# A change to a kernel

A Trainium2 kernel in Tile for eight cores. Each change is traced through the code before it is run; then its result is given, and at the end why.

## The inputs

From the reference program:

~~~python
D_MODEL = 1024
BATCH = 1
SEQ = 4096
DEPTH = 1
N_META = 16
LRU_WIDTH = 1024
LRU_HEADS = 8
LRU_BLOCK = LRU_WIDTH // LRU_HEADS
CONV_WIDTH = 4
LRU_C = 8.0
RET_HEADS = 8
RET_QK_DIM = 64
RET_V_DIM = 128
RET_QK_WIDTH = RET_HEADS * RET_QK_DIM
RET_WIDTH = RET_HEADS * RET_V_DIM
CHUNK = 128
ROPE_BASE = 10000.0
MIX_WIDTH = LRU_WIDTH + RET_WIDTH
SPLIT_SIZES = (LRU_WIDTH, LRU_WIDTH, RET_QK_WIDTH, RET_QK_WIDTH, RET_WIDTH, RET_WIDTH)
IN_WIDTH = sum(SPLIT_SIZES)
EPS = 1e-6
kernel_name = 'hymba_style_rglru_retention_hybrid'
_first_inputs = setup_float32
_narrow_inputs = setup_float32
~~~

The reference program's inputs, by name, type and shape, before any split over the cores:

~~~text
x: bfloat16 [1, 4096, 1024]
meta_tokens: bfloat16 [16, 1024]
norm_gain: bfloat16 [1, 1024]
w_in: bfloat16 [1, 1024, 5120]
conv_w: bfloat16 [1, 4, 1024]
conv_b: bfloat16 [1, 1024]
w_rg: bfloat16 [1, 8, 128, 128]
b_rg: bfloat16 [1, 1024]
w_ig: bfloat16 [1, 8, 128, 128]
b_ig: bfloat16 [1, 1024]
lru_lambda: bfloat16 [1, 1024]
ret_norm_gain: bfloat16 [1, 1024]
w_out: bfloat16 [1, 2048, 1024]
final_norm_gain: bfloat16 [1024]
~~~

## The kernel

This version passes the check below. Parts that the changes do not touch are left out, as marked.

~~~python
import numpy as np
import ml_dtypes
import concourse.bass as bass
import concourse.tile as tile
from concourse import mybir
from concourse.kernels.custom_comms.operand import get_peer_info
from concourse.libnrt import PhysicalAddress, logical_to_physical_core_id
F32 = mybir.dt.float32
BF = mybir.dt.bfloat16
ACT = mybir.ActivationFunctionType
ALU = mybir.AluOpType
GROUPS = [list(range(8))]
NT = 528
PRE = 16
EPS = 1e-6
SET_EXP = "exp_and_others"
SET_LN = "natural_log_exp_and_others"
SET_SQRT = "sqrt_and_others"
SET_SILU = "silu_and_others"
C_LX, C_LG, C_Q, C_K, C_V, C_RG = 0, 1024, 2048, 2560, 3072, 4096
def input_shard_spec():
    return {}
def _tables():
    h = np.arange(8, dtype=np.float64)
    logg = np.log1p(-np.exp2(-5.0 - h))
    p = np.arange(128)
# ... lines 27 to 41 stand in the diff
    for r in range(8):
        pos = (512 * r + np.arange(NT)).astype(np.float32)
        ang = (pos[:, None] * inv[None, :]).astype(np.float32).astype(np.float64)
        f = p % 32
        sgn = np.where((p % 64) < 32, -1.0, 1.0)
# ... lines 47 to 72 stand in the diff
    return PhysicalAddress.from_phys(
        logical_to_physical_core_id(base, arm.node_id_4), node_id=arm.node_id_4
    )
def kernel(tc: tile.TileContext, ins: dict, outs: list) -> None:
    nc = tc.nc
    PE, DVE, SC, PL, SP = nc.tensor, nc.vector, nc.scalar, nc.gpsimd, nc.sync
    out = outs[0]
    x, meta, w_in, w_out = ins["x"], ins["meta_tokens"], ins["w_in"], ins["w_out"]
    tb, tcs, tf = _tables()
    d_cb = nc.inline_tensor(tb, name="tab_b")
    d_cs = nc.inline_tensor(tcs, name="tab_cs")
    d_cf = nc.inline_tensor(tf, name="tab_f")
    from contextlib import ExitStack
    with ExitStack() as es:
        cst = es.enter_context(tc.sbuf_pool(name="cst", bufs=1))
        wp = es.enter_context(tc.sbuf_pool(name="wp", bufs=6))
        big = es.enter_context(tc.sbuf_pool(name="big", bufs=1))
        drp = es.enter_context(tc.tile_pool(name="drp", bufs=1, space=bass.MemoryType.DRAM))
        ps1 = es.enter_context(ExitStack())
        psA = ps1.enter_context(tc.psum_pool(name="psA", bufs=2))
# ... lines 93 to 125 stand in the diff
                    in_=x[0, bass.ds(pid * 512 + c * 128, n * 128), :].rearrange("(c p) d -> p c d", p=128),
                )
            load_x(0, 1)
            load_x(1, 1)
# ... lines 130 to 148 stand in the diff
            for e in range(2):
                for hf in range(2):
                    t = wp.tile([128, 8, 512], BF, name=f"wo{e}{hf}", tag="w")
                    SP.dma_start(
                        out=t[:],
                        in_=w_out[0, e * 1024 : (e + 1) * 1024, hf * 512 : (hf + 1) * 512].rearrange(
                            "(k p) c -> p k c", p=128
                        ),
# ... lines 157 to 164 stand in the diff
            ss = st.tile([128, 5], F32, name="ss")
            rs = st.tile([128, 5], F32, name="rs")
            def sumsq(c, eng):
                src, n = (xs[:, c], 128) if c < 4 else (xpre[:], 16)
                junk = st.tile([128, 1024], BF, name=f"junk{eng}")
                if eng == 0:
                    SC.activation(junk[:n], src, ACT.Square, accum_out=ss[:n, c : c + 1])
                else:
                    DVE.scalar_tensor_tensor(
                        junk[:n], src, 1.0, src, ALU.mult, ALU.mult, accum_out=ss[:n, c : c + 1]
                    )
            def rstd(c0, c1, n):
                SC.activation(rs[:n, c0:c1], ss[:n, c0:c1], ACT.Ln, scale=1.0 / 1024, bias=EPS)
                SC.activation(rs[:n, c0:c1], rs[:n, c0:c1], ACT.Exp, scale=-0.5)
            def norm_t(c):
                src, n = (xs[:, c], 128) if c < 4 else (xpre[:], 16)
                xn = st.tile([128, 1024], BF, name="xn", tag="xn", bufs=2)
                DVE.tensor_scalar(xn[:n], src, rs[:n, c : c + 1], None, ALU.mult)
# ... lines 183 to 188 stand in the diff
                    uT[:, 0:nk, c0 : c0 + n],
                    tp[:, 0:nk, 0:n],
                    gain[:, 0:nk].unsqueeze(2).to_broadcast([128, nk, n]),
                    ALU.mult,
                )
                for k in range(nk, 8):
                    SC.activation(uT[:, k, c0 : c0 + n], tp[:, k, 0:n], ACT.Copy, scale=gain[:, k : k + 1])
            with tc.manual_schedule(engines={mybir.EngineType.Activation}):
# ... lines 197 to 204 stand in the diff
                DVE.scalar_tensor_tensor(xpre[:], mt[:], flg[:16], xpre[:], ALU.mult, ALU.add)
                norm_t(0)
                norm_t(1)
                sumsq(3, 1)
                sumsq(4, 0)
                rstd(2, 4, 128)
                rstd(4, 5, 16)
# ... lines 212 to 218 stand in the diff
                al, e1, ln1, w1 = [sp1[:, n, :] for n in range(4)]
                DVE.tensor_scalar(al, lam, -1.0, None, ALU.mult)
                DVE.tensor_tensor(al, al, lam, ALU.max)
                SC.activation(e1, al, ACT.Exp, scale=-1.0)
                SC.activation(ln1, e1, ACT.Ln, bias=1.0)
                DVE.tensor_scalar(w1, e1, 1.0, -1.0, ALU.add, ALU.add)
                DVE.tensor_scalar(w1, w1, 1e-30, None, ALU.add)
                DVE.tensor_scalar(ln1, ln1, 1e-30, None, ALU.add)
                DVE.reciprocal(w1, w1)
                DVE.tensor_tensor(ln1, ln1, w1, ALU.mult)
                DVE.tensor_tensor(ln1, ln1, e1, ALU.mult)
                DVE.tensor_scalar(al, lam, -1.0, 0.0, ALU.mult, ALU.max)
                DVE.tensor_tensor(ln1, ln1, al, ALU.add)
# ... lines 232 to 263 stand in the diff
                return t.rearrange("p (a n) -> p a n", a=2)
            def proj2(w, j):
                ps = psA.tile([128, 2, 512], F32, name="ps2", tag="A")
                for k in range(8):
                    for a in range(2):
                        PE.matmul(
                            ps[:, a, 0:264],
                            w[:, k, j * 128 : (j + 1) * 128],
                            uT[:, k, a * 264 : (a + 1) * 264],
                            start=k == 0,
                            stop=k == 7,
                        )
                return ps[:, :, 0:264]
            def lru_front(j):
                ps = proj2(w_lx[j // 4], j % 4)
# ... lines 279 to 291 stand in the diff
                    ps = psA.tile([128, 2, 512], F32, name="ps2", tag="A")
                    for a in range(2):
                        PE.matmul(
                            ps[:, a, 0:264],
                            wg[:, g, j, :],
                            xc[j][:, a * 264 : (a + 1) * 264],
                            start=True,
                            stop=True,
                        )
                    gp.append(ps[:, :, 0:264])
                tr = lp.tile([128, NT], F32, name="tr", tag="tr", bufs=2)
                SC.activation(
                    half2(tr[:]), gp[0], ACT.Tanh, bias=hb[:, 0, j : j + 1], scale=0.5, accum_out=sums[:, j : j + 1]
                )
                SC.activation(half2(ti[j][:]), gp[1], ACT.Tanh, bias=hb[:, 1, j : j + 1], scale=0.5)
                SC.activation(a_t[j][:], tr[:], ACT.Exp, bias=nc4[:, j : j + 1], scale=nc4[:, j : j + 1])
                a2 = lp.tile([128, NT], F32, name="asq", tag="asq", bufs=2)
                PL.tensor_tensor(a2[:], a_t[j][:], a_t[j][:], ALU.mult)
                tl = lp.tile([128, NT], F32, name="tl", tag="tl", bufs=2)
                SC.activation(tl[:], tr[:], ACT.Tanh, bias=c4[:, j : j + 1], scale=c4[:, j : j + 1])
                DVE.tensor_reduce(spre[:, j : j + 1], tr[:, 0:PRE], mybir.AxisListType.X, ALU.add)
                DVE.scalar_tensor_tensor(b2[j][:], a2[:], 1.0, tl[:], ALU.add, ALU.mult)
                DVE.scalar_tensor_tensor(ti[j][:], ti[j][:], 1.0, xc[j][:], ALU.add, ALU.mult)
                PL.tensor_scalar(ti[j][:, 0:PRE], ti[j][:, 0:PRE], flg, None, ALU.mult)
            def rope(t, c0, n):
                for b in range(4):
                    s = b ^ 1
# ... lines 319 to 327 stand in the diff
            def v_proj(c):
                for a in range(2):
                    ps = psB.tile([128, 512], F32, name="psv1", tag="B")
                    for k in range(8):
                        PE.matmul(
                            ps[:],
                            uT[:, k, PRE + c * 128 : PRE + (c + 1) * 128],
                            w_v[a][:, k, :],
                            start=k == 0,
                            stop=k == 7,
                        )
                    SC.activation(vv[c][:, a * 512 : (a + 1) * 512], ps[:], ACT.Copy)
            def v_meta():
                psm = psB.tile([128, 8, 16], F32, name="psm", tag="B")
                for h in range(8):
                    for k in range(8):
                        PE.matmul(
                            psm[:, h, :],
                            w_v[h // 4][:, k, (h % 4) * 128 : (h % 4 + 1) * 128],
                            uT[:, k, 0:PRE],
# ... lines 348 to 350 left out
                vmT = lp.tile([128, 8, 16], BF, name="vmT")
                DVE.tensor_copy(vmT[:], psm[:])
                psv = psB.tile([16, 8, 128], BF, name="psv", tag="B")
                for h in range(8):
                    PE.transpose(psv[:, h, :], vmT[:, h, :], ident[:])
                SC.activation(vm[:], psv[:].rearrange("p h e -> p (h e)"), ACT.Copy)
            def k_tok(c):
                n = 128 if c < 4 else 16
                c0 = PRE + c * 128 if c < 4 else 0
                pk = psB.tile([128, 4, 128], BF, name="pk", tag="B")
# ... lines 361 to 537 stand in the diff
                        pS[:, hh, j, :],
                        kT[hh * 64 : hh * 64 + 64, j, PRE + c * 128 : PRE + (c + 1) * 128],
                        qT[hh * 64 : hh * 64 + 64, j, c * 128 : (c + 1) * 128],
                        start=True,
                        stop=True,
                    )
# ... lines 544 to 554 stand in the diff
                        pO[:, hh, j, :],
                        sm[:, hh, j, :],
                        vv[c][:, h * 128 : (h + 1) * 128],
                        start=j == 0,
                        stop=False,
                        skip_group_check=True,
                    )
                for h in range(8):
                    j, hh = h // 2, h % 2
# ... lines 564 to 570 stand in the diff
                    )
                bs = op.tile([128, 8, 6], F32, name="bs")
                mv = op.tile([128, 8, 2], F32, name="mv")
                rsd = op.tile([128, 2, 8], F32, name="rsd")
                for h in range(8):
# ... lines 576 to 582 stand in the diff
                for h in range(8):
                    if h % 4:
                        SC.activation(
                            on[:, h, :],
                            pO[:, h % 2, h // 2, :],
                            ACT.Identity,
                            scale=rsd[:, 0, h : h + 1],
                            bias=rsd[:, 1, h : h + 1],
                        )
                    else:
                        DVE.tensor_scalar(
                            on[:, h, :],
                            pO[:, h % 2, h // 2, :],
                            rsd[:, 0, h : h + 1],
                            rsd[:, 1, h : h + 1],
                            ALU.mult,
                            ALU.add,
# ... lines 600 to 626 stand in the diff
                        PE.matmul(
# ... lines 628 to 634 stand in the diff
                SC.activation(sq[:, 3:4], sq[:, 3:4], ACT.Exp, scale=-0.5)
                for a in range(2):
                    DVE.scalar_tensor_tensor(of[:, a], hr[:, a], sq[:, 3:4], fg2[:, a], ALU.mult, ALU.mult)
                send(c, of)
            def send(c, of):
                rows = out[0].rearrange("(r n p) f -> r n p f", r=8, n=4)[:, c]
                for arm in tc.SwitchCoreId([mybir.EngineType.Pool, mybir.EngineType.SP], n=256):
                    rank = arm.logical % 8
                    if rank:
                        peer = get_peer_info(arm.pa, _peer0(arm))
                        cc.remote_dma(
                            gath[c][rank],
                            of[:].rearrange("p a n -> p (a n)"),
                            remote_sem=cc.sems[c],
                            pid=peer.peer_pid,
                            routing_id=peer.peer_routing_id,
                            dma_engine_mask=_first8(peer.peer_dma_mask),
                        )
                    else:
                        cc.wait_entry_barrier(synchronizes=[gath[c][:]])
# ... lines 655 to 680 stand in the diff
~~~

## The check

Each version is built for the chip and then run in the instruction-level simulator with its race detector on. The run must end, and the outputs must be finite and agree with the reference within bounds. A version can fail by a data race, a semaphore race, a deadlock, NaN or inf, wrong values, a read of memory that it has not written, or a refusal by the build. The simulator fills memory that was never written with NaN and refuses most reads of bytes that still belong to an earlier tile. Tile gives a tile its slot at its first write; tiles of one tag take their slots in the order in which the code first writes them, while other ready work may be reordered; a deadlock over slots is found when the kernel is built.

## Change 1, to the kernel above

~~~diff
--- before.py
+++ after.py
@@ -27,15 +27,11 @@
     i = np.arange(128, dtype=np.float64)
     head_pj = 2 * np.arange(4)[None, :] + (p[:, None] >= 64)
     ident = np.eye(128)
-    mask = np.where(
-        i[None, None, :] >= i[:, None, None],
-        (np.exp(-(i[:, None] + 1.0) * logg[None, :]) / 8.0)[:, :, None],
-        0.0,
-    )
-    kappa = np.exp((i[None, None, :] + 1.0) * logg[head_pj][:, :, None])
-    cb = np.concatenate(
-        [ident, mask.reshape(128, -1), kappa.reshape(128, -1)], axis=1
-    ).astype(ml_dtypes.bfloat16)
+    n4 = np.arange(4, dtype=np.float64)
+    lg_ = logg[None, None, :]
+    kin = np.exp(-(i[:, None, None] + 1.0 + 128.0 * (n4[None, :, None] - 2.0)) * lg_) / 8.0
+    mask = np.where(i[None, None, None, :] >= i[:, None, None, None], kin[:, :, :, None], 0.0)
+    cb = np.concatenate([ident, mask.reshape(128, -1)], axis=1).astype(ml_dtypes.bfloat16)
     half = 32
     inv = (np.float32(10000.0) ** (-np.arange(half, dtype=np.float32) / half)).astype(np.float32)
     cs = np.zeros((8, 128, 2, NT), np.float32)
@@ -47,26 +43,27 @@
         cs[r, :, 0, :] = np.cos(ang).T[f]
         cs[r, :, 1, :] = np.sin(ang).T[f] * sgn[:, None]
     cs = cs.astype(ml_dtypes.bfloat16)
-    vdec = np.exp((127.0 - i)[:, None] * logg[None, :]) / 8.0
-    g128 = np.exp(128.0 * logg)[head_pj]
-    cf = np.zeros((8, 128, 71), np.float32)
+    kdec = np.exp((255.0 - i[:, None, None] - 128.0 * n4[None, :, None]) * lg_) / 8.0
+    scl = np.exp((i[:, None, None] + 1.0 + 128.0 * (n4[None, :, None] - 2.0)) * lg_)
+    epsk = EPS / scl**2
+    cf = np.zeros((8, 128, 123), np.float32)
     for r in range(8):
         w = np.zeros((128, 4, 7))
         for j in range(7):
             if j < r:
-                w[:, :, j] = np.exp(512.0 * (r - 1 - j) * logg)[head_pj]
-        cf[r, :, 0:8] = vdec
-        cf[r, :, 8:12] = g128
-        cf[r, :, 12:40] = w.reshape(128, 28)
+                w[:, :, j] = np.exp(512.0 * (r - j) * logg)[head_pj]
+        cf[r, :, 0:32] = kdec.reshape(128, 32)
+        cf[r, :, 32:60] = w.reshape(128, 28)
         m = (np.arange(7) < r).astype(np.float32)
-        cf[r, :, 40:47] = m * (np.arange(7) > 0)
-        cf[r, :, 47:54] = (1 - m) * (np.arange(7) > 0)
-        cf[r, :, 54:61] = m
+        cf[r, :, 60:67] = m * (np.arange(7) > 0)
+        cf[r, :, 67:74] = (1 - m) * (np.arange(7) > 0)
+        cf[r, :, 74:81] = m
         f = 1.0 if r == 0 else 0.0
-        cf[r, :, 61] = f
-        cf[r, :, 62] = 1 - f
-        dec = np.exp((15.0 - np.arange(16))[:, None] * logg[None, :]) / 8.0 * f
-        cf[r, :16, 63:71] = dec
+        cf[r, :, 81] = f
+        cf[r, :, 82] = 1 - f
+        dec = np.exp((271.0 - np.arange(16))[:, None] * logg[None, :]) / 8.0 * f
+        cf[r, :16, 83:91] = dec
+        cf[r, :, 91:123] = epsk.reshape(128, 32)
     return cb, cs, cf
 def _peer0(arm):
     base = arm.logical - arm.logical % 8
@@ -93,33 +90,38 @@
         psB = ps1.enter_context(tc.psum_pool(name="psB", bufs=4))
         pid = SP.partition_id()
         SC.preload_act_table_set(SET_LN)
-        cb = cst.tile([128, 1024 + 512], BF, name="cb")
+        cb = cst.tile([128, 4096], BF, name="cb")
         ident = cst.tile([128, 128], BF, name="ident")
-        maskb = cb[:, 0:1024].rearrange("p (h c) -> p h c", h=8)
-        kap = cb[:, 1024:1536].rearrange("p (j c) -> p j c", j=4)
+        maskb = cb[:].rearrange("p (n j a c) -> p n a j c", n=4, j=4, a=2)
         cs = cst.tile([128, 2, NT], BF, name="cs")
-        cf = cst.tile([128, 71], F32, name="cf")
-        vdec, g128 = cf[:, 0:8], cf[:, 8:12]
-        wR = cf[:, 12:40].rearrange("p (j r) -> p j r", j=4)
-        mA, nA, mH = cf[:, 40:47], cf[:, 47:54], cf[:, 54:61]
-        flg, nflg = cf[:, 61:62], cf[:, 62:63]
-        mdec = cf[:16, 63:71]
+        cf = cst.tile([128, 123], F32, name="cf")
+        kdec = cf[:, 0:32].rearrange("p (n h) -> p n h", n=4)
+        wU = cf[:, 32:60]
+        mA, nA, mH = cf[:, 60:67], cf[:, 67:74], cf[:, 74:81]
+        flg, nflg = cf[:, 81:82], cf[:, 82:83]
+        mdec = cf[:16, 83:91]
+        epsk = cf[:, 91:123].rearrange("p (n h) -> p n h", n=4)
+        xs = big.tile([128, 4, 1024], BF, name="xs")
+        fg = cst.tile([128, 1024], BF, name="fg")
+        wd = big.tile([128, 28, 128], BF, name="wd")
         with tc.sbuf_pool(name="st", bufs=1) as st:
             warm = st.tile([128, 512], BF, name="warm")
             DVE.memset(warm[:], 0.0)
             wps = psB.tile([128, 512], F32, name="wps", tag="B")
-            for n in range(12):
+            for n in range(16):
                 PE.matmul(wps[:], warm[:, 0:128], warm[:], start=True, stop=True)
-            vrow = st.tile([80, 128], BF, name="vrow")
-            xs = st.tile([128, 4, 1024], BF, name="xs")
+            vrowA = st.tile([56, 128], BF, name="vrowA")
+            vrowB = st.tile([24, 128], BF, name="vrowB")
             xp = st.tile([16, 1024], BF, name="xp")
             mt = st.tile([16, 1024], BF, name="mt")
             SC.dma_start(out=ident[:], in_=d_cb[:, 0:128])
-            SC.dma_start(out=mt[:], in_=meta[:, :])
-            for n, nm in enumerate(["norm_gain", "conv_b", "b_rg", "b_ig", "lru_lambda", "ret_norm_gain"]):
-                PL.dma_start(out=vrow[n * 8 : n * 8 + 8, :], in_=ins[nm][0, :].rearrange("(t c) -> t c", c=128))
-            PL.dma_start(out=vrow[48:80, :], in_=ins["conv_w"][0].rearrange("k (t c) -> (k t) c", c=128))
-            PL.dma_start(out=cb[:], in_=d_cb[:, 128:1664])
+            for n, nm in enumerate(["norm_gain", "conv_b", "lru_lambda"]):
+                SC.dma_start(out=vrowA[n * 8 : n * 8 + 8, :], in_=ins[nm][0, :].rearrange("(t c) -> t c", c=128))
+            SC.dma_start(out=vrowA[24:56, :], in_=ins["conv_w"][0].rearrange("k (t c) -> (k t) c", c=128))
+            PL.dma_start(out=mt[:], in_=meta[:, :])
+            for n, nm in enumerate(["b_rg", "b_ig", "ret_norm_gain"]):
+                PL.dma_start(out=vrowB[n * 8 : n * 8 + 8, :], in_=ins[nm][0, :].rearrange("(t c) -> t c", c=128))
+            PL.dma_start(out=fg[:], in_=ins["final_norm_gain"][:].unsqueeze(0).to_broadcast([128, 1024]))
             def load_x(c, n):
                 SP.dma_start(
                     out=xs[:, c : c + n, :],
@@ -130,19 +132,25 @@
             SP.dma_start(out=cf[:], in_=d_cf[bass.ds(pid, 1), :, :].rearrange("o p f -> p (o f)"))
             SP.dma_start(out=xp[:], in_=x[0, bass.ds(((pid + 7) % 8) * 512 + 496, 16), :])
             load_x(2, 2)
-            def load_w(col, name):
+            def load_w(col, name, parts=1):
                 t = wp.tile([128, 8, 512], BF, name=name, tag="w")
-                SP.dma_start(out=t[:], in_=w_in[0, :, col : col + 512].rearrange("(k p) c -> p k c", p=128))
+                n = 512 // parts
+                for b in range(parts):
+                    SP.dma_start(
+                        out=t[:, :, b * n : (b + 1) * n],
+                        in_=w_in[0, :, col + b * n : col + (b + 1) * n].rearrange("(k p) c -> p k c", p=128),
+                    )
                 return t
-            w_lx = [load_w(C_LX, "wlx0")]
+            w_lx = [load_w(C_LX, "wlx0", 2)]
+            w_k = load_w(C_K, "wk")
             wg = big.tile([128, 2, 8, 128], BF, name="wg")
             SP.dma_start(out=wg[:, 0], in_=ins["w_rg"][0].rearrange("h i j -> i h j"))
             SP.dma_start(out=wg[:, 1], in_=ins["w_ig"][0].rearrange("h i j -> i h j"))
-            w_k = load_w(C_K, "wk")
             w_lx.append(load_w(C_LX + 512, "wlx1"))
             SP.dma_start(out=cs[:], in_=d_cs[bass.ds(pid, 1)].rearrange("o p a t -> p (o a) t"))
             w_v = [load_w(C_V + 512 * i, f"wv{i}") for i in range(2)]
             w_q = load_w(C_Q, "wq")
+            SP.dma_start(out=cb[:], in_=d_cb[:, 128:4224])
             w_lg = [load_w(C_LG + 512 * i, f"wlg{i}") for i in range(2)]
             w_rg = [load_w(C_RG + 512 * i, f"wrg{i}") for i in range(2)]
             w_o = []
@@ -157,8 +165,9 @@
                     )
                     w_o.append(t)
             vec = cst.tile([128, 10, 8], F32, name="vec")
-            gain, convb, brg, big_, lam, rgain = [vec[:, n, :] for n in range(6)]
-            cw = [vec[:, 6 + n, :] for n in range(4)]
+            gain, convb, lam = [vec[:, n, :] for n in range(3)]
+            cw = [vec[:, 3 + n, :] for n in range(4)]
+            rgain = vec[:, 9, :]
             hb = cst.tile([128, 2, 8], F32, name="hb")
             uT = big.tile([128, 8, NT], BF, name="uT")
             xpre = st.tile([16, 1024], BF, name="xpre")
@@ -183,6 +192,9 @@
                 tp = psB.tile([128, 8, 128], BF, name="tp", tag="B")
                 for k in range(8):
                     PE.transpose(tp[:, k, 0:n], xn[:n, k * 128 : (k + 1) * 128], ident[:n, :n])
+                if c < 3:
+                    for n in range(3):
+                        PE.matmul(wps[:], warm[:, 0:128], warm[:], start=True, stop=True)
                 c0 = PRE + c * 128 if c < 4 else 0
                 nk = 5 if c < 4 else 8
                 DVE.tensor_tensor(
@@ -197,8 +209,8 @@
                 sumsq(0, 0)
                 sumsq(1, 1)
                 vps = psB.tile([128, 80], BF, name="vps", tag="B")
-                PE.transpose(vps[:], vrow[:], ident[:80, :80])
-                DVE.tensor_copy(vec[:].rearrange("p a t -> p (a t)"), vps[:])
+                PE.transpose(vps[:, 0:56], vrowA[:], ident[:56, :56])
+                DVE.tensor_copy(vec[:, 0:7, :].rearrange("p a t -> p (a t)"), vps[:, 0:56])
                 rstd(0, 2, 128)
                 sumsq(2, 0)
                 DVE.tensor_scalar(xpre[:], xp[:], nflg[:16], None, ALU.mult)
@@ -212,7 +224,12 @@
                 norm_t(4)
                 norm_t(2)
                 norm_t(3)
-                DVE.tensor_scalar(hb[:], vec[:, 2:4, :], 0.5, None, ALU.mult)
+                vps2 = psB.tile([128, 24], BF, name="vps2", tag="B")
+                PE.transpose(vps2[:], vrowB[:], ident[:24, :24])
+                DVE.tensor_copy(vec[:, 7:10, :].rearrange("p a t -> p (a t)"), vps2[:])
+                DVE.tensor_scalar(hb[:], vec[:, 7:9, :], 0.5, None, ALU.mult)
+                for i in range(28):
+                    PL.tensor_scalar(wd[:, i, :], ident[:], wU[:, i : i + 1], None, ALU.mult)
                 c4 = cst.tile([128, 8], F32, name="c4")
                 nc4 = cst.tile([128, 8], F32, name="nc4")
                 sp1 = st.tile([128, 4, 8], F32, name="sp1")
@@ -232,32 +249,29 @@
                 DVE.tensor_scalar(c4[:], ln1, 4.0, None, ALU.mult)
                 DVE.tensor_scalar(nc4[:], ln1, -4.0, None, ALU.mult)
                 SC.preload_act_table_set(SET_EXP)
-        hy = big.tile([128, 8, 512], BF, name="hy")
-        lg = big.tile([128, 8, 512], BF, name="lg")
-        rg = big.tile([128, 8, 512], BF, name="rg")
         kT = big.tile([128, 4, NT], BF, name="kT")
         qT = big.tile([128, 4, 512], BF, name="qT")
         vv = [big.tile([128, 1024], BF, name=f"v{c}") for c in range(4)]
         vm = big.tile([16, 1024], BF, name="vm")
         kt = [big.tile([128, 512], BF, name=f"kt{c}") for c in range(4)]
         ktm = big.tile([16, 512], BF, name="ktm")
-        KV = [big.tile([128, 4, 128], BF, name=f"kv{c}") for c in range(4)]
-        KVm = big.tile([128, 4, 128], F32, name="kvm")
+        Tc = [big.tile([128, 4, 128], BF, name=f"Tc{c}") for c in range(4)]
         Sall = big.tile([128, 8, 512], BF, name="Sall")
         Sloc = big.tile([128, 512], BF, name="Sloc")
-        Rf = [big.tile([128, 4, 128], F32, name=f"Rf{i}") for i in range(2)]
-        Rb = [big.tile([128, 4, 128], BF, name=f"Rb{c}") for c in range(4)]
+        Ub = [big.tile([128, 4, 128], BF, name=f"Ub{c}") for c in range(4)]
         Lall = big.tile([128, 8, 16], F32, name="Lall")
         Lloc = big.tile([128, 8, 2], F32, name="Lloc")
         hin = big.tile([128, 8], F32, name="hin")
         h15 = big.tile([128, 8], F32, name="h15")
+        lq = es.enter_context(tc.sbuf_pool(name="lq", bufs=1))
+        a_t = [lq.tile([128, NT], F32, name=f"at{j}") for j in range(8)]
+        ti = [lq.tile([128, NT], BF, name=f"ti{j}") for j in range(8)]
+        xc = [lq.tile([128, NT], BF, name=f"xc{j}") for j in range(8)]
+        b2 = [lq.tile([128, NT], BF, name=f"b2{j}") for j in range(8)]
+        hy = [t[:, 0:512] for t in xc]
+        lg = [t[:, 0:512] for t in b2]
         with tc.sbuf_pool(name="lru", bufs=1) as lp:
-            a_t = [lp.tile([128, NT], F32, name=f"at{j}") for j in range(8)]
-            xc = [lp.tile([128, NT], BF, name=f"xc{j}") for j in range(8)]
-            ti = [lp.tile([128, NT], BF, name=f"ti{j}") for j in range(8)]
-            b2 = [lp.tile([128, NT], BF, name=f"b2{j}") for j in range(8)]
             swp = lp.tile([128, 4, NT], BF, name="swp")
-            tmp = lp.tile([128, 4, NT], BF, name="tmp")
             sums = lp.tile([128, 8], F32, name="sums")
             spre = lp.tile([128, 8], F32, name="spre")
             def half2(t):
@@ -279,13 +293,16 @@
                 lx = lp.tile([128, 3 + NT], BF, name="lx", tag="lx", bufs=2)
                 DVE.memset(lx[:, 0:3], 0.0)
                 SC.activation(half2(lx[:, 3 : 3 + NT]), ps, ACT.Copy)
-                cv = lp.tile([128, NT], F32, name="cv", tag="cv", bufs=2)
+                cv = [lp.tile([128, NT], BF, name=f"cv{n}", bufs=2 if n == 3 else 1) for n in range(4)]
+                PL.tensor_scalar(cv[0][:], lx[:, 0:NT], cw[0][:, j : j + 1], None, ALU.mult)
                 DVE.tensor_scalar(
-                    cv[:], lx[:, 3 : 3 + NT], cw[3][:, j : j + 1], convb[:, j : j + 1], ALU.mult, ALU.add
-                )
-                for n, s in ((2, 2), (1, 1)):
-                    DVE.scalar_tensor_tensor(cv[:], lx[:, s : s + NT], cw[n][:, j : j + 1], cv[:], ALU.mult, ALU.add)
-                DVE.scalar_tensor_tensor(xc[j][:], lx[:, 0:NT], cw[0][:, j : j + 1], cv[:], ALU.mult, ALU.add)
+                    cv[3][:], lx[:, 3 : 3 + NT], cw[3][:, j : j + 1], convb[:, j : j + 1], ALU.mult, ALU.add
+                )
+                for n in (2, 1):
+                    DVE.tensor_scalar(cv[n][:], lx[:, n : n + NT], cw[n][:, j : j + 1], None, ALU.mult)
+                DVE.tensor_tensor(cv[3][:], cv[3][:], cv[2][:], ALU.add)
+                DVE.tensor_tensor(cv[1][:], cv[1][:], cv[0][:], ALU.add)
+                DVE.tensor_tensor(xc[j][:], cv[3][:], cv[1][:], ALU.add)
             def lru_gates(j):
                 gp = []
                 for g in range(2):
@@ -319,9 +336,9 @@
                     PL.dma_start(out=swp[b * 32 : b * 32 + 32, :, 0:n], in_=t[s * 32 : s * 32 + 32])
                 co = cs[:, 0:1, c0 : c0 + n].to_broadcast([128, 4, n])
                 si = cs[:, 1:2, c0 : c0 + n].to_broadcast([128, 4, n])
-                DVE.tensor_tensor(tmp[:, :, 0:n], t, co, ALU.mult)
+                DVE.tensor_tensor(t, t, co, ALU.mult)
                 DVE.tensor_tensor(swp[:, :, 0:n], swp[:, :, 0:n], si, ALU.mult)
-                DVE.tensor_tensor(t, tmp[:, :, 0:n], swp[:, :, 0:n], ALU.add)
+                DVE.tensor_tensor(t, t, swp[:, :, 0:n], ALU.add)
             def k_proj(j):
                 ps = proj2(w_k, j)
                 SC.activation(half2(kT[:, j, :]), ps, ACT.Copy)
@@ -361,177 +378,154 @@
                 for j in range(4):
                     PE.transpose(pk[:n, j, :], kT[:, j, c0 : c0 + n], ident[:])
                 dst = kt[c] if c < 4 else ktm
-                dec = vdec if c < 4 else mdec
+                dec = kdec[:, c, :] if c < 4 else mdec
                 DVE.tensor_tensor(
                     dst[:].rearrange("p (h d) -> p h d", h=8),
                     pk[:n].rearrange("p j (a d) -> p (j a) d", a=2),
                     dec.unsqueeze(2).to_broadcast([n, 8, 64]),
                     ALU.mult,
                 )
-            def kv_mm(kt_, v_):
+            def kv_all():
                 ps = psB.tile([128, 4, 128], F32, name="pkv", tag="B")
-                for j in range(4):
-                    for hh in range(2):
-                        h = 2 * j + hh
-                        PE.matmul(
-                            ps[hh * 64 : hh * 64 + 64, j, :],
-                            kt_[:, h * 64 : h * 64 + 64],
-                            v_[:, h * 128 : (h + 1) * 128],
-                            start=True,
-                            stop=True,
-                        )
-                return ps
+                for c in range(5):
+                    kt_, v_ = (ktm, vm) if c == 0 else (kt[c - 1], vv[c - 1])
+                    for j in range(4):
+                        for hh in range(2):
+                            h = 2 * j + hh
+                            PE.matmul(
+                                ps[hh * 64 : hh * 64 + 64, j, :],
+                                kt_[:, h * 64 : h * 64 + 64],
+                                v_[:, h * 128 : (h + 1) * 128],
+                                start=c == 0 and j == 0,
+                                stop=c == 4,
+                                skip_group_check=True,
+                            )
+                    if c < 4:
+                        SC.activation(Tc[c][:], ps[:], ACT.Copy)
+                    else:
+                        SC.activation(Sloc[:], ps[:].rearrange("p j e -> p (j e)"), ACT.Copy)
             def q_proj(j):
                 ps = psB.tile([128, 512], F32, name="psq", tag="B")
                 for k in range(8):
                     PE.matmul(ps[:], w_q[:, k, j * 128 : (j + 1) * 128], uT[:, k, PRE:NT], start=k == 0, stop=k == 7)
-                DVE.tensor_tensor(
-                    qT[:, j, :].rearrange("p (n c) -> p n c", n=4),
-                    ps[:].rearrange("p (n c) -> p n c", n=4),
-                    kap[:, j : j + 1, :].to_broadcast([128, 4, 128]),
-                    ALU.mult,
-                )
+                SC.activation(qT[:, j, :], ps[:], ACT.Copy)
+            def u_state():
+                ps = psB.tile([128, 4, 128], F32, name="pU", tag="B")
+                for j in range(4):
+                    for r in range(7):
+                        PE.matmul(
+                            ps[:, j, :],
+                            wd[:, j * 7 + r, :],
+                            Sall[:, r, j * 128 : (j + 1) * 128],
+                            start=j == 0 and r == 0,
+                            stop=r == 6,
+                            skip_group_check=True,
+                        )
+                for c in range(4):
+                    DVE.tensor_tensor(Ub[c][:], ps[:], Tc[c][:], ALU.add)
+            order = tc.manual_schedule(engines={mybir.EngineType.Activation})
+            order.__enter__()
             lru_front(0)
+            lru_front(1)
             k_proj(0)
             k_proj(1)
-            lru_front(1)
+            lru_front(2)
             k_proj(2)
             k_proj(3)
             rope(kT[:], 0, NT)
-            lru_front(2)
             lru_gates(0)
+            lru_front(3)
             v_proj(0)
-            lru_front(3)
             lru_gates(1)
+            lru_front(4)
             v_proj(1)
-            lru_front(4)
             lru_gates(2)
+            lru_front(5)
             v_proj(2)
-            lru_front(5)
             lru_gates(3)
+            lru_front(6)
             v_proj(3)
-            lru_front(6)
             lru_gates(4)
+            lru_front(7)
             v_meta()
             for c in range(5):
                 k_tok(c)
-            lru_front(7)
             lru_gates(5)
-            ps = kv_mm(ktm, vm)
-            SC.activation(KVm[:], ps[:], ACT.Copy)
-            cur = KVm
-            for c in range(4):
-                ps = kv_mm(kt[c], vv[c])
-                SC.activation(KV[c][:], ps[:], ACT.Copy)
-                nxt = Rf[c % 2] if c < 3 else None
-                for j in range(4):
-                    o = nxt[:, j, :] if nxt is not None else Sloc[:, j * 128 : (j + 1) * 128]
-                    DVE.scalar_tensor_tensor(o, cur[:, j, :], g128[:, j : j + 1], ps[:, j, :], ALU.mult, ALU.add)
-                cur = nxt
+            q_proj(0)
+            lru_gates(6)
+            kv_all()
             with tc.collective(replica_groups=GROUPS, shared_outs=[Sall[:]], sems=1) as cc:
                 inc = cc.remote_dma_broadcast_einops(Sall[:], Sloc[:], remote_sem=cc.sems[0], repeat="R p f -> S p R f")
                 cc.wait_inc(cc.sems[0], inc, acquire=[Sall[:]])
-            q_proj(0)
-            lru_gates(6)
             q_proj(1)
             lru_gates(7)
             q_proj(2)
             q_proj(3)
             rope(qT[:], PRE, 512)
+            DVE.tensor_tensor(sums[:], sums[:], spre[:], ALU.subtract)
+            DVE.scalar_tensor_tensor(sums[:], sums[:], 512.0, nc4[:], ALU.add, ALU.mult)
+            SC.activation(Lloc[:, :, 0], sums[:], ACT.Exp)
             SC.preload_act_table_set(SET_SQRT)
             for j in range(8):
                 SC.activation(b2[j][:], b2[j][:], ACT.Sqrt, scale=0.25)
                 DVE.tensor_tensor(ti[j][:], b2[j][:], ti[j][:], ALU.mult)
                 hs = lp.tile([128, NT], F32, name="hs", tag="tl", bufs=2)
                 DVE.tensor_tensor_scan(hs[:], a_t[j][:], ti[j][:], 0.0, ALU.mult, ALU.add)
-                DVE.tensor_copy(Lloc[:, j, 1:2], hs[:, NT - 1 : NT])
-                DVE.tensor_copy(h15[:, j : j + 1], hs[:, PRE - 1 : PRE])
-            DVE.tensor_tensor(sums[:], sums[:], spre[:], ALU.subtract)
-            DVE.scalar_tensor_tensor(sums[:], sums[:], 512.0, nc4[:], ALU.add, ALU.mult)
-            SC.preload_act_table_set(SET_EXP)
-            SC.activation(Lloc[:, :, 0], sums[:], ACT.Exp)
+                PL.tensor_copy(Lloc[:, j, 1:2], hs[:, NT - 1 : NT])
+                PL.tensor_copy(h15[:, j : j + 1], hs[:, PRE - 1 : PRE])
             with tc.collective(replica_groups=GROUPS, shared_outs=[Lall[:]], sems=1) as cc:
                 inc = cc.remote_dma_broadcast_einops(
                     Lall[:], Lloc[:].rearrange("p t a -> p (t a)"), remote_sem=cc.sems[0], repeat="R p f -> S p R f"
                 )
                 cc.wait_inc(cc.sems[0], inc, acquire=[Lall[:]])
-            SC.preload_act_table_set(SET_SILU)
-            for t, w2 in ((lg, w_lg), (rg, w_rg)):
-                for j in range(8):
-                    ps = psB.tile([128, 512], F32, name="psg", tag="B")
-                    for k in range(8):
-                        PE.matmul(
-                            ps[:],
-                            w2[j // 4][:, k, (j % 4) * 128 : (j % 4 + 1) * 128],
-                            uT[:, k, PRE:NT],
-                            start=k == 0,
-                            stop=k == 7,
-                        )
-                    SC.activation(t[:, j, :], ps[:], ACT.Silu)
-                    if t is rg:
-                        PL.tensor_scalar(t[:, j, :], t[:, j, :], rgain[:, j : j + 1], None, ALU.mult)
-            SC.preload_act_table_set(SET_LN)
-            for j in range(4):
-                for r in range(7):
-                    DVE.scalar_tensor_tensor(
-                        Rf[0][:, j, :],
-                        Sall[:, r, j * 128 : (j + 1) * 128],
-                        wR[:, j, r : r + 1],
-                        (KVm if r == 0 else Rf[0])[:, j, :],
-                        ALU.mult,
-                        ALU.add,
-                    )
-            d0 = lp.tile([128, 8, 7], F32, name="d0")
-            d1 = lp.tile([128, 8, 7], F32, name="d1")
-            Lv = Lall[:, 0:7, :].rearrange("p r (t a) -> p t r a", a=2)
-            def bc(v):
-                return v.unsqueeze(1).to_broadcast([128, 8, 7])
-            DVE.tensor_tensor(d0[:], Lv[:, :, :, 0], bc(mA), ALU.mult)
-            DVE.tensor_tensor(d0[:], d0[:], bc(nA), ALU.add)
-            DVE.tensor_tensor(d1[:], Lv[:, :, :, 1], bc(mH), ALU.mult)
-            d2 = lp.tile([128, 8, 7], F32, name="d2")
-            DVE.tensor_tensor_scan(
-                d2[:].rearrange("p t r -> p (t r)"),
-                d0[:].rearrange("p t r -> p (t r)"),
-                d1[:].rearrange("p t r -> p (t r)"),
-                0.0,
-                ALU.mult,
-                ALU.add,
-            )
-            DVE.tensor_tensor(hin[:], d2[:, :, 6], h15[:], ALU.add)
-            for j in range(8):
-                DVE.tensor_tensor_scan(
-                    hy[:, j, :], a_t[j][:, PRE:NT], ti[j][:, PRE:NT], hin[:, j : j + 1], ALU.mult, ALU.add
-                )
-                DVE.tensor_tensor(hy[:, j, :], hy[:, j, :], lg[:, j, :], ALU.mult)
-        for c in range(4):
-            SC.activation(Rb[c][:], Rf[c % 2][:], ACT.Copy)
-            if c < 3:
-                for j in range(4):
-                    DVE.scalar_tensor_tensor(
-                        Rf[(c + 1) % 2][:, j, :],
-                        Rf[c % 2][:, j, :],
-                        g128[:, j : j + 1],
-                        KV[c][:, j, :],
-                        ALU.mult,
-                        ALU.add,
-                    )
-        ps1.close()
+        SC.preload_act_table_set(SET_SILU)
+        def gate(t, w2, j):
+            ps = psB.tile([128, 512], F32, name="psg", tag="B")
+            for k in range(8):
+                PE.matmul(
+                    ps[:],
+                    w2[j // 4][:, k, (j % 4) * 128 : (j % 4 + 1) * 128],
+                    uT[:, k, PRE:NT],
+                    start=k == 0,
+                    stop=k == 7,
+                )
+            SC.activation(t[j], ps[:], ACT.Silu)
+            if t is not lg:
+                PL.tensor_scalar(t[j], t[j], rgain[:, j : j + 1], None, ALU.mult)
         gath = [drp.tile([8, 128, 1024], BF, name=f"gath{c}") for c in range(4)]
         with (
             tc.sbuf_pool(name="op", bufs=2) as op,
-            tc.psum_pool(name="psS", bufs=2) as psS,
-            tc.psum_pool(name="psP", bufs=3) as psP,
-            tc.psum_pool(name="psT", bufs=1) as psT,
             tc.collective(replica_groups=GROUPS, shared_outs=[g[:] for g in gath], sems=4) as cc,
         ):
-            fg = op.tile([128, 1024], BF, name="fg", bufs=1)
-            SC.dma_start(out=fg[:], in_=ins["final_norm_gain"][:].unsqueeze(0).to_broadcast([128, 1024]))
-            xr = op.tile([128, 4, 1024], BF, name="xr", bufs=1)
-            SP.dma_start(out=xr[:], in_=x[0, bass.ds(pid * 512, 512), :].rearrange("(c p) d -> p c d", p=128))
             on_, yr, pss = {}, {}, {}
+            rgt = op.tile([128, 8, 512], BF, name="rgt", bufs=1)
+            rg = [rgt[:, j, :] for j in range(8)]
+            def lru_tail():
+                d0 = op.tile([128, 8, 7], F32, name="d0")
+                d1 = op.tile([128, 8, 7], F32, name="d1")
+                Lv = Lall[:, 0:7, :].rearrange("p r (t a) -> p t r a", a=2)
+                def bc(v):
+                    return v.unsqueeze(1).to_broadcast([128, 8, 7])
+                DVE.tensor_tensor(d0[:], Lv[:, :, :, 0], bc(mA), ALU.mult)
+                DVE.tensor_tensor(d0[:], d0[:], bc(nA), ALU.add)
+                DVE.tensor_tensor(d1[:], Lv[:, :, :, 1], bc(mH), ALU.mult)
+                d2 = op.tile([128, 8, 7], F32, name="d2")
+                DVE.tensor_tensor_scan(
+                    d2[:].rearrange("p t r -> p (t r)"),
+                    d0[:].rearrange("p t r -> p (t r)"),
+                    d1[:].rearrange("p t r -> p (t r)"),
+                    0.0,
+                    ALU.mult,
+                    ALU.add,
+                )
+                DVE.tensor_tensor(hin[:], d2[:, :, 6], h15[:], ALU.add)
+                for j in range(8):
+                    DVE.tensor_tensor_scan(
+                        hy[j], a_t[j][:, PRE:NT], ti[j][:, PRE:NT], hin[:, j : j + 1], ALU.mult, ALU.add
+                    )
+                    (DVE if j % 2 else PL).tensor_tensor(hy[j], hy[j], lg[j], ALU.mult)
             def att_s(c):
-                pS = psS.tile([128, 2, 4, 128], F32, name="pS", tag="A")
+                pS = psA.tile([128, 2, 4, 128], F32, name="pS", tag="A")
                 for h in range(8):
                     j, hh = h // 2, h % 2
                     PE.matmul(
@@ -544,11 +538,11 @@
                 sm = op.tile([128, 2, 4, 128], BF, name="sm")
                 for hh in range(2):
                     DVE.tensor_tensor(
-                        sm[:, hh], pS[:, hh], maskb.rearrange("p (j a) c -> p a j c", a=2)[:, hh], ALU.mult
+                        sm[:, hh], pS[:, hh], maskb[:, c, hh], ALU.mult
                     )
                 return sm
             def att_o(c, sm):
-                pO = psS.tile([128, 2, 4, 128], F32, name="pO", tag="A")
+                pO = psA.tile([128, 2, 4, 128], F32, name="pO", tag="A")
                 for h in range(8):
                     j, hh = h // 2, h % 2
                     PE.matmul(
@@ -564,7 +558,7 @@
                     PE.matmul(
                         pO[:, hh, j, :],
                         qT[hh * 64 : hh * 64 + 64, j, c * 128 : (c + 1) * 128],
-                        Rb[c][hh * 64 : hh * 64 + 64, j, :],
+                        Ub[c][hh * 64 : hh * 64 + 64, j, :],
                         start=False,
                         stop=True,
                         skip_group_check=True,
@@ -576,7 +570,8 @@
                     DVE.bn_stats(bs[:, h, :], pO[:, h % 2, h // 2, :])
                 for h in range(8):
                     DVE.bn_aggr(mv[:, h, :], bs[:, h, :])
-                SC.activation(rsd[:, 0, :], mv[:, :, 1], ACT.Ln, bias=EPS)
+                DVE.tensor_tensor(rsd[:, 0, :], mv[:, :, 1], epsk[:, c, :], ALU.add)
+                SC.activation(rsd[:, 0, :], rsd[:, 0, :], ACT.Ln)
                 SC.activation(rsd[:, 0, :], rsd[:, 0, :], ACT.Exp, scale=-0.5)
                 DVE.scalar_tensor_tensor(rsd[:, 1, :], mv[:, :, 0], -1.0, rsd[:, 0, :], ALU.mult, ALU.mult)
                 on = op.tile([128, 8, 128], BF, name="on")
@@ -600,27 +595,27 @@
                         )
                 on_[c] = on
             def att_t(c):
-                pT = psT.tile([128, 8, 128], BF, name="pT")
+                pT = psB.tile([128, 8, 128], BF, name="pT", tag="B")
                 for h in range(8):
                     PE.transpose(pT[:, h, :], on_[c][:, h, :], ident[:])
                 y = op.tile([128, 8, 128], BF, name="yr")
-                DVE.tensor_tensor(y[:], pT[:], rg[:, :, c * 128 : (c + 1) * 128], ALU.mult)
+                DVE.tensor_tensor(y[:], pT[:], rgt[:, :, c * 128 : (c + 1) * 128], ALU.mult)
                 yr[c] = y
             def out_l(c):
                 pss[c] = []
                 for a in range(2):
-                    ps = psP.tile([128, 512], F32, name="psO")
+                    ps = psB.tile([128, 512], F32, name="psO", tag="B")
                     for e in range(8):
                         PE.matmul(
-                            ps[:], hy[:, e, c * 128 : (c + 1) * 128], w_o[a][:, e, :], start=e == 0, stop=False,
+                            ps[:], hy[e][:, c * 128 : (c + 1) * 128], w_o[a][:, e, :], start=e == 0, stop=False,
                             skip_group_check=True,
                         )
                     pss[c].append(ps)
             def out_r(c):
                 hr = op.tile([128, 2, 512], F32, name="hr")
-                oo = op.tile([128, 512], BF, name="oo")
+                oo = op.tile([128, 512], BF, name="oo", bufs=1)
                 sq = op.tile([128, 4], F32, name="sq")
-                of = op.tile([128, 2, 512], BF, name="of", bufs=4)
+                of = op.tile([128, 2, 512], BF, name="of", bufs=3)
                 fg2 = fg[:].rearrange("p (a n) -> p a n", a=2)
                 for a in range(2):
                     for e in range(8):
@@ -628,7 +623,7 @@
                             pss[c][a][:], yr[c][:, e, :], w_o[2 + a][:, e, :], start=False, stop=e == 7,
                             skip_group_check=True,
                         )
-                    DVE.tensor_tensor(hr[:, a], pss[c][a][:], xr[:, c, a * 512 : (a + 1) * 512], ALU.add)
+                    DVE.tensor_tensor(hr[:, a], pss[c][a][:], xs[:, c, a * 512 : (a + 1) * 512], ALU.add)
                     SC.activation(oo[:], hr[:, a], ACT.Square, accum_out=sq[:, a : a + 1])
                 DVE.tensor_tensor(sq[:, 2:3], sq[:, 0:1], sq[:, 1:2], ALU.add)
                 SC.activation(sq[:, 3:4], sq[:, 2:3], ACT.Ln, scale=1.0 / 1024, bias=EPS)
@@ -655,26 +650,39 @@
                         cc.wait_inc(cc.sems[c], 7 * 8, acquire=[gath[c][:]])
                         SP.dma_start(out=rows[0], in_=of[:].rearrange("p a n -> p (a n)"))
                         SP.dma_start(out=rows[1:8], in_=gath[c][1:8])
-            sm0 = att_s(0)
-            att_o(0, sm0)
-            sm1 = att_s(1)
+            sm = {}
+            for j in range(8):
+                gate(lg, w_lg, j)
+            u_state()
+            lru_tail()
+            for j in range(4):
+                gate(rg, w_rg, j)
+            sm[0] = att_s(0)
+            gate(rg, w_rg, 4)
+            gate(rg, w_rg, 5)
+            gate(rg, w_rg, 6)
+            gate(rg, w_rg, 7)
+            SC.preload_act_table_set(SET_LN)
+            att_o(0, sm[0])
+            sm[1] = att_s(1)
             out_l(0)
+            att_o(1, sm[1])
             att_t(0)
-            att_o(1, sm1)
             out_r(0)
-            sm2 = att_s(2)
+            sm[2] = att_s(2)
             out_l(1)
+            att_o(2, sm[2])
             att_t(1)
-            att_o(2, sm2)
             out_r(1)
-            sm3 = att_s(3)
+            sm[3] = att_s(3)
             out_l(2)
+            att_o(3, sm[3])
             att_t(2)
-            att_o(3, sm3)
             out_r(2)
             out_l(3)
             att_t(3)
             out_r(3)
+            order.__exit__(None, None, None)
 def _first8(mask):
     bits = [b for b in range(16) if mask >> b & 1][-8:]
     return sum(1 << b for b in bits)
~~~

### Trace

1. Diff in order.
 - Tables: `mask` becomes (128,4,8,128), `cb` 4224 columns; `cf` 71 to 123 columns with `kdec`, `w`, `epsk`.
 - Setup: `cb` 4096 wide, `xs`, `fg`, `wd` moved or added; `vrow` split into A/B; DMAs change queues; `load_w` gains `parts`; the `cb` load moves to SP after `wq`.
 - `vec` rows reordered.
 - `norm_t`: three extra matmuls into `wps` when `c < 3`.
 - `vps` narrowed, `vps2` added, 28 PL ops fill `wd`.
 - `hy`, `lg` become slices of `xc`, `b2`, in new pool `lq`.
 - Convolution uses four bf16 `cv` tiles; `rope` is in place.
 - `kv_all`, `u_state` replace the recurrent state; ACT gets a manual order over the main part.
 - Gates, tail, attention and output run under `op`, using psA/psB; `ps1.close()` goes.

2. Are the table indices consistent? `cf`: 0:32, 32:60, 60:67, 67:74, 74:81, 81, 82, 83:91, 91:123; the reads use the same bounds. `cb` is 128 + 4·8·128 = 4224, and `d_cb[:, 128:4224]` is 4096. `maskb` splits h as (j a), so h = 2j + a, matching `h // 2, h % 2`. Consistent.

3. Is the algebra consistent? A key at t = 128n + i carries g^(255−t)/8 in both `kdec` and `kin`; meta at m−16 gives 271−m. The query factor `scl` = g^(t−255) is dropped, and the normalisation absorbs it through `epsk = EPS / scl**2`. Moving core j's state to core r costs g^(512(r−j)), which is the new `w`. It holds.

4. `vec`: `vrowA` rows 0:24 are gain, convb, lam, and 24:56 the four conv taps, giving vec rows 0–6; `vrowB` gives 7–9, and `hb` takes 7:9. The names match the rows.

5. `norm_t`, with its new block. The function begins `src, n = (xs[:, c], 128) if c < 4 else (xpre[:], 16)`. The transposes write `tp[:, k, 0:n]` with n = 128. Then comes:
`if c < 3:` / `for n in range(3):` / `PE.matmul(wps[:], warm[:, 0:128], warm[:], start=True, stop=True)`.
Question: does the loop variable disturb the row count? It is the same local name, and Python keeps the loop's last value. After the loop, n = 2.

6. Following it for c = 0: c0 = 16, nk = 5. The evacuation writes `uT[:, 0:nk, c0 : c0 + n]`, so columns 16:18 for k 0–4, reading `tp[:, 0:nk, 0:n]`, columns 0:2. The broadcast `[128, nk, n]` is [128,5,2], so shapes agree and nothing is refused on shape. The ACT loop for k 5–7 also writes `uT[:, k, c0 : c0 + n]`, columns 16:18.
For c = 1: columns 144:146. For c = 2: 272:274. For c = 3 the block is skipped, n = 128, and columns 400:528 are complete. For c = 4, n = 16 and columns 0:16 are complete.
So columns 18:144, 146:272 and 274:400 of `uT` are left unwritten, 378 of 528.

7. Does another line write `uT`? It is allocated once in `big` with bufs=1. The printed writers are only the two in `norm_t`; there is no memset. `norm_t` is called once each for 0, 1, 4, 2, 3. Readers: `lru_front(0)` runs `proj2`, which takes `uT[:, k, a * 264 : (a + 1) * 264]`; with a = 0 that covers 18:144 and 146:264 unwritten. `v_proj`, `q_proj` and `gate` read them too. The first projection therefore streams bytes that nobody has written, on every core and every schedule. The simulator's fill there is NaN, which a matmul would spread into the conv, gates and keys.

8. PSUM slots around `wps`: it stays live until `norm_t(2)`, holding one of four B slots while `vps` and the `tp` tiles pass through the other three. Slots are taken from a free pool, so `tp` can reuse `vps`'s slot. No cycle.

9. `kv_all`: per hh, `start=c == 0 and j == 0` clears that half's bits over the bank. j = 1..3 then overwrite cleared columns, and c = 1..4 add. The Trainium skill's PSUM page states exactly this clearing per bank × quadrant, and allows a synchronised mid-group read. The ACT copy for chunk c is ordered before the next matmuls by Tile's tracking. `u_state` has the same form with one start at j = r = 0. Clean.

10. Slices: `hy[j]` overwrites `xc[j]` after the gates have read it; `lg[j]` overwrites `b2[j]` after the `ti` product. Tile orders both. In `rope`, the in-place product must follow the swap DMAs' reads, a WAR on the same tile.

11. Output slots: in psB, at most two `psO` of c, one `pT`, then the next `psO` after `out_r` has read. Four suffice. `on` with two buffers: `att_t(0)` precedes `att_o(2)`. ACT in code order meets no instruction that needs a later one.

12. SBUF space at the widest point, in bytes: cst 13568, wp 49152, big 69632, lq 42240, op 37888; total 212480 against about 212,800. It fits by about 300 by this count, narrowly.

13. Weighing. Space is tight but adds up. The shadowed `n` in `norm_t` is certain: 378 columns of `uT` stay unwritten and the first `proj2` reads them. The forecast is a read of never-written memory, with NaN as its consequence if the run carries on.

Verdict before the run: it reads memory that it has not written, or goes out of bounds (chance of passing: 3 in 100).

### Result

The version read memory that it had not written, or went out of bounds.

~~~text
concourse.bass_interp.WorkerFailure: Worker process crashed during simulation: 1 (exit code 1), 2 (exit code 1), 3 (exit code 1), 4 (exit code 1), 5 (exit code 1), 6 (exit code 1), 7 (exit code 1), 8 (exit code 1)
Worker 1 raised RuntimeError: Attempt to read data for sbuf tensor uT_198 (id: 35) accessed memory that's partially uninitialized
(The other workers' errors are in this exception's `raised`, and on stderr.)
~~~

## Trying a fix

Step 5 of the trace found this fault, and steps 6 and 7 followed it. The message's `uT_198`, partially uninitialized, is the tile `uT`, whose columns past `c0 + 2` stay unwritten for c = 0, 1 and 2. The repair must leave `n` at the row count, so the loop variable needs its own name.

~~~diff
--- before.py
+++ after.py
@@ -194,5 +194,5 @@
                     PE.transpose(tp[:, k, 0:n], xn[:n, k * 128 : (k + 1) * 128], ident[:n, :n])
                 if c < 3:
-                    for n in range(3):
+                    for _ in range(3):
                         PE.matmul(wps[:], warm[:, 0:128], warm[:], start=True, stop=True)
                 c0 = PRE + c * 128 if c < 4 else 0
~~~

With `n` still 128 after the block, `norm_t` writes `uT` columns 16:528 from chunks 0 to 3 and 0:16 from c = 4, so `proj2` reads only written bytes. The patch adds no tile. What the early stop hid remains: the narrow space total, which the build evidently accepted, the manual Activation order, the slices of `xc` and `b2`, and the values with the query factor dropped. The trace found these sound, so a pass is more likely than not. Chance of passing: 77 in 100.

The patched version passed the check.

The run confirms the one-line rename: `uT` is filled and the outputs agree with the reference. The patched version was not run on a chip. It cures the fault rather than quieting the check, since the missing columns now hold data, and it gives up nothing: the three extra matmuls stay in each call with `c < 3`. Other printed loops over `n`, such as `for n in (2, 1):` in `lru_front`, overwrite no row count read later, so no other place needs mending.

## Why change 1 failed

The deciding rule is Python's, read from the code: the variable of a `for` statement is an ordinary local of its function and keeps its last value. Before the change `norm_t` looped only over `k` after setting `n`, so the row count reached both evacuations intact. The ban on reading unwritten memory is in the stated check. A chip would be harmed too (not run): every projection except `v_meta` and `v_proj(3)`, which read only written columns, would use whatever bytes SBUF held there.

The trace in hindsight. Steps 5, 6 and 7 decided the case, and they hold. The first reader that step 7 names is likely the one reported, though the message names none. Step 12's sum, 212480 against about 212,800 bytes, recounts from the printed tiles; lines 348 to 350 end a matmul call in `v_meta` and hold no tile. The patched version differs from the failing one in one line, so its pass also settles, as far as the simulator goes, the doubts over the in-place `rope` and the accumulation groups. Step 13 named no second fault.

To carry over. When a loop is inserted into a function, compare its variable with every local name read after the loop, since a reused row count can shrink later slices on both sides without any shape error.
